# A change to a kernel

A Trainium2 kernel in Tile for eight cores. Each change is traced through the code before it is run; then its result is given, and at the end why.

## The inputs

From the reference program:

~~~python
D_MODEL = 1024
BATCH = 1
SEQ = 1024
DEPTH = 1
N_ATTN_HEADS = 8
ATTN_HEAD_DIM = 64
ATTN_WIDTH = N_ATTN_HEADS * ATTN_HEAD_DIM
N_REC_HEADS = 4
REC_HEAD_DIM = 128
REC_WIDTH = N_REC_HEADS * REC_HEAD_DIM
D_MIX = ATTN_WIDTH + REC_WIDTH
IN_COLS = 3 * ATTN_WIDTH + N_ATTN_HEADS + 4 * REC_WIDTH
SPLIT_POINTS = (ATTN_WIDTH, 2 * ATTN_WIDTH, 3 * ATTN_WIDTH,
                3 * ATTN_WIDTH + N_ATTN_HEADS,
                3 * ATTN_WIDTH + N_ATTN_HEADS + REC_WIDTH,
                3 * ATTN_WIDTH + N_ATTN_HEADS + 2 * REC_WIDTH,
                3 * ATTN_WIDTH + N_ATTN_HEADS + 3 * REC_WIDTH)
D_FF = 2816
CONV_WIDTH = 3
FOX_BLOCK = 128
HGRN_CHUNK = 64
LN_EPS = 1e-5
RMS_EPS = 1e-6
DEEPNORM_ALPHA = (2.0 * DEPTH) ** 0.25
DEEPNORM_BETA = (8.0 * DEPTH) ** -0.25
kernel_name = 'hybrid_fox_hgrn2_deepnorm'
_drawn_inputs = setup_float32
def setup_float32(seed: int = 0) -> dict:
    key = jax.random.key(0)
    ks = jax.random.split(key, 17)
    def nrm(k, shape, scale):
        return jax.random.normal(k, shape, jnp.float32) * scale
    col_scale = jnp.concatenate([
        jnp.ones((2 * ATTN_WIDTH,), jnp.float32),
        jnp.full((ATTN_WIDTH,), DEEPNORM_BETA, jnp.float32),
        jnp.ones((N_ATTN_HEADS + 2 * REC_WIDTH,), jnp.float32),
        jnp.full((REC_WIDTH,), DEEPNORM_BETA, jnp.float32),
        jnp.ones((REC_WIDTH,), jnp.float32)])
    return {
        'x': nrm(ks[0], (BATCH, SEQ, D_MODEL), 1.0),
        'ln_emb_g': 1.0 + nrm(ks[1], (D_MODEL,), 0.05),
        'ln_emb_b': nrm(ks[2], (D_MODEL,), 0.02),
        'w_in': nrm(ks[3], (DEPTH, D_MODEL, IN_COLS), D_MODEL ** -0.5) * col_scale,
        'fox_f_bias': 1.0 + nrm(ks[4], (DEPTH, N_ATTN_HEADS), 0.1),
        'fox_norm_g': 1.0 + nrm(ks[5], (DEPTH, ATTN_WIDTH), 0.05),
        'hgrn_lower_bounds': nrm(ks[6], (DEPTH, REC_WIDTH), 0.1),
        'hgrn_norm_g': 1.0 + nrm(ks[7], (DEPTH, REC_WIDTH), 0.05),
        'w_o': nrm(ks[8], (DEPTH, D_MIX, D_MODEL), D_MIX ** -0.5 * DEEPNORM_BETA),
        'ln_mix_g': 1.0 + nrm(ks[9], (DEPTH, D_MODEL), 0.05),
        'ln_mix_b': nrm(ks[10], (DEPTH, D_MODEL), 0.02),
        'w_up': nrm(ks[11], (DEPTH, D_MODEL, 2 * D_FF), D_MODEL ** -0.5 * DEEPNORM_BETA),
        'conv_w': nrm(ks[12], (DEPTH, CONV_WIDTH, 2 * D_FF), CONV_WIDTH ** -0.5),
        'conv_b': nrm(ks[13], (DEPTH, 2 * D_FF), 0.02),
        'w_down': nrm(ks[14], (DEPTH, D_FF, D_MODEL), D_FF ** -0.5 * DEEPNORM_BETA),
        'ln_ffn_g': 1.0 + nrm(ks[15], (DEPTH, D_MODEL), 0.05),
        'ln_ffn_b': nrm(ks[16], (DEPTH, D_MODEL), 0.02),
    }
def setup_float32(seed=0):
    import zlib
    import numpy as np
    out = dict(_drawn_inputs(seed))
    spreads = {}
    factors = {'fox_f_bias': 3.291,
     'fox_norm_g': 3.367,
     'hgrn_norm_g': 5.851,
     'ln_mix_b': 2.9,
     'conv_b': 8.0,
     'ln_ffn_b': 2.86}
    for name, (base, spread) in spreads.items():
        noise = np.random.default_rng([zlib.crc32(name.encode()), seed]).standard_normal(out[name].shape)
        drawn = base * np.exp(spread * noise) if base else spread * noise
        out[name] = __import__('jax').numpy.asarray(drawn.astype(out[name].dtype))
    for name, factor in factors.items():
        out[name] = (out[name] * factor).astype(out[name].dtype)
    return out
def setup_inputs():
    return {k: jnp.asarray(v).astype(jnp.bfloat16) for k, v in setup_float32(0).items()}
~~~

## The kernel

This version passes the check below. Parts that the changes do not touch are left out, as marked.

~~~python
from contextlib import ExitStack
import numpy as np
import ml_dtypes
from concourse import mybir, bass
from concourse.libnrt import PhysicalAddress, get_dma_mask_from_physical, logical_to_physical_core_id, TRN2_NUM_CORES_PER_NODE
from concourse.kernels.custom_comms.operand import DstId, remote_transfer
AF = mybir.ActivationFunctionType
ALU = mybir.AluOpType
AX = mybir.AxisListType
BF = mybir.dt.bfloat16
F32 = mybir.dt.float32
U8 = mybir.dt.uint8
# ... lines 13 to 18 left out
def _tables():
    bf = ml_dtypes.bfloat16
    p = np.arange(128)
    ident = np.eye(128, dtype=np.float32)
# ... lines 23 to 27 left out
    cf = np.concatenate([tri, np.ones((128, 128), np.float32)], axis=1)
# ... lines 29 to 37 left out
    for par in range(2):
        vmask[par][:, par * 64:par * 64 + 64] = 1
        vfill[par][:, (1 - par) * 64] = 1.0
    for r in range(8):
        par = r % 2
# ... lines 43 to 48 left out
def after(tc, inst, target, sync=True):
    cls = mybir.DependencyClass.Sync if sync else mybir.DependencyClass.NoSync
    tc.add_manual_dep(inst.ins, target.ins.name, mybir.DependencyInfo(cls, mybir.DependencyReason.DATA), reason="order")
def kernel(tc, ins, outs):
    nc = tc.nc
    V, S, T, P, D = nc.vector, nc.scalar, nc.tensor, nc.gpsimd, nc.sync
# ... lines 55 to 59 left out
    par = pid % 2
# ... lines 61 to 67 left out
    with tc.sbuf_pool(name="pers", bufs=1) as pp:
        wup = pp.tile([128, 8, 5632], BF, name="wup")
        wo = pp.tile([128, 8, 1024], BF, name="wo")
        xn = [pp.tile([128, 8, 4, 128], BF, name=f"xn{i}", tag=f"xn{i}") for i in range(2)]
        xr = pp.tile([128, 8, 132], BF, name="xr")
# ... lines 73 to 75 left out
        ctab = pp.tile([128, 4], F32, name="ctab")
        epst = pp.tile([128, 4], F32, name="epst")
        ident, mqk, mkq = cb[:, 0:128], cb[:, 128:256], cb[:, 256:384]
        ones_b, ones128, ones1024 = cb[:, 384:512], cb[:, 512:640], cb[:, 640:768]
# ... lines 80 to 84 left out
        with tc.sbuf_pool(name="ph1", bufs=1) as p1:
# ... lines 86 to 92 left out
            wr = [p1.tile([128, 8, 128], BF, name=f"wr{i}", tag=f"wr{i}") for i in range(4)]
            fbb = p1.tile([128, 1], BF, name="fbb")
            fb = p1.tile([128, 1], F32, name="fb")
            cf = p1.tile([128, 256], F32, name="cf")
            lmask = p1.tile([128, 3, 128], U8, name="lmask")
            vaug = p1.tile([128, 8, 128], BF, name="vaug")
# ... lines 99 to 107 left out
            with tc.psum_pool(name="ps0", bufs=1) as ps0:
# ... lines 109 to 132 left out
                for i in range(9):
                    wm = T.matmul(pwarm[:], lhsT=ident, rhs=xh[:, 0:512], start=True, stop=True)
# ... lines 135 to 138 left out
            gfox = p1.tile([128, 1], F32, name="gfox")
# ... lines 140 to 142 left out
            ka = p1.tile([128, 1024], BF, name="ka", tag="ka")
# ... lines 144 to 175 left out
            vrec = p1.tile([128, 4, 128], BF, name="vrec")
            silq = p1.tile([128, 512], BF, name="silq")
            kk = p1.tile([128, 512], BF, name="kk")
            gate = p1.tile([128, 512], BF, name="gate")
            lf = p1.tile([128, 8], F32, name="lf")
            zf = p1.tile([128, 8], F32, name="zf")
            fsend = [p1.tile([128, 8, 66], BF, name=f"fsend{i}") for i in range(2)]
            rsend = p1.tile([128, 8, 68], BF, name="rsend")
            x1T = pp.tile([128, 8, 132], BF, name="x1T")
            rrecv = pp.tile([128, 8, 68], BF, name="rrecv")
            frecv = [pp.tile([128, 8, 66], BF, name=f"frecv{i}") for i in range(2)]
            with tc.psum_pool(name="psA", bufs=1, reuse_waits="tile") as psA:
                BUFS = {"h": 2, "s1": 2, "s2": 2, "pO": 1, "sm": 1}
                def bank(tag, shape=(128, 512), dt=F32):
                    return psA.tile(list(shape), dt, name="bk_" + tag, tag=tag, bufs=BUFS[tag])
                def half_rows(k):
                    return xn[k // 4][:, bass.ds(par * 4, 4), k % 4, :]
# ... lines 193 to 206 left out
                order = ExitStack()
# ... lines 208 to 220 left out
                pr = [bank("h"), bank("h"), None]
                pq = [bank("s1"), bank("s1")]
                def proj(i, wi, kh_):
                    for k in range(kh_ * 4, kh_ * 4 + 4):
                        T.matmul(pr[i][:].rearrange("p (r s) -> p r s", r=4), lhsT=wr[wi][:, k, :], rhs=half_rows(k), start=k == 0, stop=k == 7)
# ... lines 226 to 231 left out
                s_f = p1.tile([128, 512], F32, name="s_f", tag="e_", bufs=2)
                e_q = p1.tile([128, 512], F32, name="e_q", tag="g_", bufs=2)
                eb = p1.tile([128, 4, 128], F32, name="eb")
                S.activation(e_f[:], pr[0][:], AF.Exp, scale=-1.0)
                V.tensor_scalar(e_f[:], e_f[:], 4.85e8, None, ALU.min)
                S.activation(e_q[:], pr[1][:], AF.Exp, scale=-1.0)
                V.tensor_scalar(e_q[:], e_q[:], 1e18, None, ALU.min)
                S.activation(Lf[:], e_f[:], AF.Ln, bias=1.0)
                V.tensor_tensor_scan(bpf, rmask[:].rearrange("p c t -> p (c t)"), Lf[:], 0.0, ALU.mult, ALU.add)
                S.activation(s_f[:], Lf[:], AF.Exp, scale=-1.0)
                S.activation(e_q[:], e_q[:], AF.Ln, bias=1.0)
                V.tensor_tensor(kk[:], e_f[:], s_f[:], ALU.mult)
                pvs = [bank("sm", (128, 4, 72)), bank("pO", (128, 4, 72))]
                for t in range(8):
                    for k in range(8):
                        T.matmul(pvs[t // 4][:, t % 4, :], lhsT=xn[k // 4][:, t, k % 4, :], rhs=wv[:, k, :], start=k == 0, stop=k == 7)
                for b in range(2):
                    V.tensor_scalar(zf[:, b * 4:b * 4 + 4], pvs[b][:, :, bass.ds(pid + 64, 1)].rearrange("p t o -> p (t o)"), fb[:, 0:1], None, ALU.add)
                az = p1.tile([128, 8], F32, name="az")
                V.scalar_tensor_tensor(az[:], zf[:], -1.0, zf[:], ALU.mult, ALU.min)
                S.activation(eb[:], bp[:], AF.Exp, scale=-1.0)
                S.activation(e_q[:], e_q[:], AF.Exp, scale=-1.0)
                S.activation(az[:], az[:], AF.Exp)
                pvr = bank("s2", (128, 4, 128))
                for st_ in range(4):
                    for k in range(8):
                        T.matmul(pvr[:, st_, :], lhsT=xn[k // 4][:, bass.ds(par * 4 + st_, 1), k % 4, :].rearrange("p o s -> p (o s)"), rhs=wr[2][:, k, :], start=k == 0, stop=k == 7)
                kh = p1.tile([128, 4, 128], BF, name="kh")
                d0 = p1.tile([128, 512], F32, name="D", tag="D", bufs=3)
                e0 = p1.tile([128, 512], BF, name="E", tag="E", bufs=4)
                q4 = silq[:].rearrange("p (c t) -> p c t", c=4)
                P.tensor_tensor(d0[:].rearrange("p (c t) -> p c t", c=4), bp[:], bp[:, :, 127:128].to_broadcast([128, 4, 128]), ALU.subtract)
                S.activation(e0[:], d0[:], AF.Exp)
                S.activation(az[:], az[:], AF.Ln, bias=1.0)
                V.tensor_tensor(silq[:], pr[1][:], e_q[:], ALU.mult)
                V.tensor_tensor(kh[:], kk[:].rearrange("p (c t) -> p c t", c=4), e0[:].rearrange("p (c t) -> p c t", c=4), ALU.mult)
                V.scalar_tensor_tensor(lf[:], zf[:], 0.0, az[:], ALU.min, ALU.subtract)
# ... lines 269 to 277 stand in the diff
                def qa_out(n):
                    S.activation(qa[0:64, n * 512:(n + 1) * 512], pq[n][0:64, :], AF.Copy, scale=0.125)
                def ka_out(n):
                    V.tensor_copy(ka[0:64, n * 512:(n + 1) * 512], pq[n][64:128, :])
                Mt, Ev = {}, {}
                def level_exp(li):
                    h = (64, 32, 16, 8)[li]
                    nb = 512 // (2 * h)
                    Dd = p1.tile([128, 512], F32, name="D", tag="D", bufs=3)
                    Ee = p1.tile([128, 512], BF, name="E", tag="E", bufs=4)
                    dv = Dd[:].rearrange("p (b t) -> p b t", b=nb)
                    Ev[li] = ev = Ee[:].rearrange("p (b t) -> p b t", b=nb)
                    bv = bpf.rearrange("p (b t) -> p b t", b=nb)
                    P.tensor_tensor(dv, bv, bv[:, :, h - 1:h].to_broadcast([128, nb, 2 * h]), ALU.subtract)
                    S.activation(ev[:, :, 0:h], dv[:, :, 0:h], AF.Exp)
                    S.activation(ev[:, :, h:2 * h], dv[:, :, h:2 * h], AF.Exp, scale=-1.0)
                def level_mul(li):
                    h = (64, 32, 16, 8)[li]
                    nb = 512 // (2 * h)
                    M = Mt[li] = p1.tile([128, 512], BF, name="M", tag="M", bufs=5)
                    mvw = M[:].rearrange("p (b t) -> p b t", b=nb)
                    V.tensor_tensor(mvw[:, :, 0:h], Ev[li][:, :, 0:h], kk[:].rearrange("p (b t) -> p b t", b=nb)[:, :, 0:h], ALU.mult)
                    V.tensor_tensor(mvw[:, :, h:2 * h], Ev[li][:, :, h:2 * h], silq[:].rearrange("p (b t) -> p b t", b=nb)[:, :, h:2 * h], ALU.mult)
                def level_mm(li):
                    h = (64, 32, 16, 8)[li]
                    M = Mt[li]
                    pl = Mt[li, "p"] = bank("h", (128, 4, 128))
                    for c in range(4):
                        T.matmul(pl[:, c, :], lhsT=M[:, c * 128:(c + 1) * 128], rhs=M[:, c * 128:(c + 1) * 128], start=True, stop=True)
                def level_put(li):
                    pl = Mt[li, "p"]
                    if li == 0:
                        S.copy(PT[0:64, :, 64:128], pl[0:64, :, 64:128])
                    elif li == 1:
                        S.copy(PT[0:32, :, 32:64], pl[0:32, :, 32:64])
                        S.copy(PT[64:96, :, 96:128], pl[64:96, :, 96:128])
                    else:
                        V.copy_predicated(PT[:], lmask[:, li - 2, :].unsqueeze(1).to_broadcast([128, 4, 128]), pl[:])
                dg = {}
                def diag8_d():
                    b8 = bpf.rearrange("p (b t) -> p b t", b=64)
                    dg["D"] = p1.tile([128, 512], F32, name="D", tag="D", bufs=3)
                    P.tensor_tensor(dg["D"][:].rearrange("p (b t) -> p b t", b=64), b8, b8[:, :, 3:4].to_broadcast([128, 64, 8]), ALU.subtract)
                def diag8_exp():
                    Eq = p1.tile([128, 512], BF, name="E", tag="E", bufs=4)
                    Ek = p1.tile([128, 512], BF, name="E", tag="E", bufs=4)
                    S.activation(Eq[:], dg["D"][:], AF.Exp, scale=-1.0)
                    S.activation(Ek[:], dg["D"][:], AF.Exp)
                    dg["E"] = Eq, Ek
                def diag8_mul():
                    Eq, Ek = dg["E"]
                    Qd = p1.tile([128, 512], BF, name="Qd", tag="M", bufs=5)
                    Kd = p1.tile([128, 512], BF, name="Kd", tag="M", bufs=5)
                    V.tensor_tensor(Qd[:], Eq[:], silq[:], ALU.mult)
                    V.tensor_tensor(Kd[:], Ek[:], kk[:], ALU.mult)
                    dg["M"] = Kd, Qd
                def diag8_mm():
                    Kd, Qd = dg["M"]
                    pl = Mt[4, "p"] = bank("h", (128, 4, 128))
# ... lines 337 to 359 stand in the diff
                ka_out(0)
                level_exp(3)
                khT = p1.tile([128, 4, 128], BF, name="khT")
                S.copy(khT[:], pkt[:])
                pcrs = [bank("s2"), bank("s2")]
                diag8_d()
# ... lines 366 to 400 stand in the diff
                def state_send():
                    with tc.collective(replica_groups=G, shared_outs=[Sall[:]], sems=1) as cc:
                        cc.remote_dma_broadcast_einops(Sall[:], Sb[:, 3, :], remote_sem=cc.sems[0], repeat="R p f -> S p R f")
                        cc.wait_inc(cc.sems[0], 16, acquire=[Sall[:]])
                    P.tensor_copy(Sb[:, 0:3, :], Sf[:])
                gT = p1.tile([128, 8, 132], BF, name="gT", tag="wr0")
                bT = p1.tile([128, 8, 132], BF, name="bT", tag="wr1")
                tapv = ctap[:].rearrange("p (j t) -> p j t", j=4)
                pwc = {}
                def vectors_mm():
                    pw = bank("sm", (128, 200), BF)
                    T.transpose(pw[:, 0:18], vr2[:], ident[0:18, 0:18])
                    T.transpose(pw[:, 24:112], tr0[:], ident[0:88, 0:88])
                    T.transpose(pw[:, 112:200], tr1[:], ident[0:88, 0:88])
                    pwc[0] = pw
                def vectors():
                    V.tensor_copy(cvec[:, 16:34], pwc[0][:, 0:18])
                    V.tensor_copy(ctap[:], pwc[0][:, 24:200])
                    V.tensor_tensor(gfox[:], cvec[:, 32:33], ctab[:, 0:1], ALU.mult)
                    V.tensor_scalar(tapv[:, :, 22:44], tapv[:, :, 22:44], 1.0 / ALPHA, None, ALU.mult)
                def ln_tables():
                    P.tensor_copy(gT[:], cvec[:, 16:24].unsqueeze(2).to_broadcast([128, 8, 132]))
                    P.tensor_copy(bT[:], cvec[:, 24:32].unsqueeze(2).to_broadcast([128, 8, 132]))
# ... lines 424 to 433 stand in the diff
                def gate2_():
                    S.activation(e_g[:], e_g[:], AF.Ln, bias=1.0)
                    S.activation(e_g[:], e_g[:], AF.Exp, scale=-1.0)
                def gate3():
                    V.tensor_tensor(gate[:], pr[2][:], e_g[:], ALU.mult)
                mx = p1.tile([128, 8, 2], F32, name="mx")
# ... lines 440 to 451 stand in the diff
                            T.matmul(pS[:, i * 128 - n0:w - n0], lhsT=ident, rhs=mqk, start=False, stop=True)
                        mxb[i].append(pS[:, 0:n1 - n0])
                def red(i):
                    for c, src in enumerate(mxb[i]):
                        V.tensor_reduce(mx[:, i, c:c + 1], src, AX.X, ALU.max)
                    V.tensor_reduce(mb[:, i:i + 1], mx[:, i, 0:len(mxb[i])], AX.X, ALU.max, negate=True)
                def row(i):
                    pm = bank("sm", (128, 128))
                    T.matmul(pm[0:1, :], lhsT=mb[:, i:i + 1], rhs=ident, start=True, stop=True)
                    S.copy(qa[96:97, i * 128:(i + 1) * 128], pm[0:1, :])
                def S_(i):
                    pr_ = p1.tile([128, 8, 128], BF, name="probs", tag="probs", bufs=3)
                    prb[i] = pr_
                    qsl = slice(i * 128, (i + 1) * 128)
                    sb_[i] = []
                    for c in range(0, i + 1, 4):
                        pS = bank("s2", (128, 4, 128))
                        js = range(c, min(c + 4, i + 1))
                        for j in js:
                            lastj = j == js[-1]
                            if j == i:
                                T.matmul(pS[:, j - c, :], lhsT=ident, rhs=mkq, start=j == c, stop=False, skip_group_check=True)
                            T.matmul(pS[:, j - c, :], lhsT=ka[:, j * 128:(j + 1) * 128], rhs=qa[:, qsl], start=j == c and j != i, stop=lastj, skip_group_check=True)
                        sb_[i].append((c, js[-1] + 1, pS))
                def ex(i):
# ... lines 477 to 512 stand in the diff
                def rec_mm(part):
                    if part == 0:
                        po = rec["po"] = bank("h", (128, 4, 128))
                        for c in range(4):
                            T.matmul(po[:, c, :], lhsT=vrec[:, c, :], rhs=PT[:, c, :], start=c == 0, stop=False, skip_group_check=True)
                            if c:
                                T.matmul(po[:, c, :], lhsT=Sb[:, c - 1, :], rhs=qh[:, c, :], start=False, stop=False, skip_group_check=True)
                    else:
                        T.matmul(rec["po"][:].rearrange("p c t -> p (c t)"), lhsT=Sx[:], rhs=qf[:].rearrange("p c t -> p (c t)"), start=False, stop=True, skip_group_check=True)
                def rec_sq():
                    rec["pof"] = rec["po"][:].rearrange("p c t -> p (c t)")
                    rec["sq"] = p1.tile([128, 512], BF, name="sq", tag="sq")
                    S.activation(rec["sq"][:], rec["pof"], AF.Square)
                def rec_ss():
                    rec["pss"] = bank("h")
                    T.matmul(rec["pss"][:], lhsT=ones128, rhs=rec["sq"][:], start=True, stop=True)
                def rec_act():
                    rr = p1.tile([128, 512], F32, name="rr", tag="e_", bufs=2)
                    rec["rrb"] = p1.tile([128, 512], BF, name="rrb")
                    S.activation(rr[:], rec["pss"][:], AF.Ln, bias=epst[:, 1:2])
                    S.activation(rec["rrb"][:], rr[:], AF.Exp, scale=-0.5)
                def rec_put():
                    rrb, pof = rec["rrb"], rec["pof"]
                    V.scalar_tensor_tensor(rrb[:], gate[:], cvec[:, 33:34], rrb[:], ALU.mult, ALU.mult)
# ... lines 537 to 664 stand in the diff
                for m in range(8):
                    mm = T.matmul(pst[:, 1, :], lhsT=ones1024, rhs=z2[:, m, :], start=False, stop=m == 7, skip_group_check=True)
                pwm = bank("s2")
                for i in range(12):
                    wm = T.matmul(pwm[:], lhsT=ident, rhs=kk[:], start=True, stop=True)
                    after(tc, wm, mm, sync=False)
                mub = p1.tile([128, 132], BF, name="mub", tag="sq")
                musq = p1.tile([128, 132], F32, name="musq", tag="e_", bufs=2)
                var = p1.tile([128, 132], F32, name="var", tag="e_", bufs=2)
                rsb = p1.tile([128, 132], BF, name="rsb", tag="og")
                S.activation(musq[:], pst[:, 0, :], AF.Square)
                V.tensor_copy(mub[:], pst[:, 0, :])
                V.tensor_tensor(var[:], pst[:, 1, :], musq[:], ALU.subtract)
                V.tensor_scalar(var[:], var[:], 0.0, None, ALU.max)
                S.activation(var[:], var[:], AF.Ln, bias=epst[:, 0:1])
                rsi = S.activation(rsb[:], var[:], AF.Exp, scale=-0.5)
                gel = S.preload_act_table_set("gelu_and_others")
                after(tc, gel, rsi, sync=False)
                V.tensor_tensor(z[:], z[:], mub[:].unsqueeze(1).to_broadcast([128, 8, 132]), ALU.subtract)
                V.tensor_tensor(z[:], z[:], gT[:], ALU.mult)
                for hh in range(2):
                    hs = slice(hh * 4, hh * 4 + 4)
                    V.tensor_tensor(z[:, hs, :], z[:, hs, :], rsb[:].unsqueeze(1).to_broadcast([128, 4, 132]), ALU.mult)
                    V.tensor_tensor(x1T[:, hs, :], z[:, hs, :], bT[:, hs, :], ALU.add)
        with tc.sbuf_pool(name="ph2", bufs=1, reuse_waits="tile") as p2:
# ... lines 690 to 692 left out
            load_up(6, gate2)
            nu = 7
            for i in range(11):
                load(wd[:, 2 * i:2 * i + 2, :], wdr[:, 2 * i:2 * i + 2, :], gate2)
                if i % 2 and nu < 11:
                    load_up(nu, gate2)
                    nu += 1
            load(gb[:, 0, :], ins["ln_ffn_g"][0].partition_broadcast(128), gate2)
# ... lines 701 to 708 left out
            with tc.psum_pool(name="psF", bufs=1) as psF:
# ... lines 710 to 779 left out
                with tc.collective(replica_groups=G, shared_outs=[g4[0][:], g4[1][:]], sems=4) as cc:
                    for arm in tc.SwitchCoreId([mybir.EngineType.Pool], n=4 * NODE):
# ... lines 782 to 785 left out
                        for i in (0, 1, 3, 2):
                            cc.remote_dma_fused([remote_transfer(dst_ids=[DstId(rid=arm.pa.rid, pnc=PhysicalAddress.from_phys(p0).pnc)], dma_engine_mask=m,
                                                                 remote_sem=cc.sems[i].sem, src=ob[:, i * 256:(i + 1) * 256], dst=g4[i // 2][:, i % 2, me, :])])
# ... lines 789 to 798 left out
~~~

## The check

Each version is built for the chip and then run in the instruction-level simulator with its race detector on. The run must end, and the outputs must be finite and agree with the reference within bounds. A version can fail by a data race, a semaphore race, a deadlock, NaN or inf, wrong values, a read of memory that it has not written, or a refusal by the build. The simulator fills memory that was never written with NaN and refuses most reads of bytes that still belong to an earlier tile. Tile gives a tile its slot at its first write; tiles of one tag take their slots in the order in which the code first writes them, while other ready work may be reordered; a deadlock over slots is found when the kernel is built. The race detector takes semaphore waits and drains, with what follows from them, as order. Queue order serves between TensorE's matmuls and transposes, except in the row-tile case below; on another engine it does not order a compute instruction's write after an earlier compute instruction's read, whatever the distance. It also counts as data races, when nothing orders them, two engines on one PSUM bank and 32-partition quadrant, reads included; two matmuls from different row tiles of one tiling mode into one bank and quadrant; and two Pool instructions in which different Q7 cores both read or both write the same 16 partitions, the cores being counted from each operand's start partition. A wait on an engine's compute instruction covers its earlier compute instructions. Most reads of SBUF or PSUM bytes last written under another tensor's name are refused, padding included.

## Change 1, to the kernel above

~~~diff
--- before.py
+++ after.py
@@ -269,9 +269,6 @@
                 lpre = p1.tile([128, 8], F32, name="lpre")
                 V.memset(lpre[:, 0:1], 0.0)
                 V.tensor_tensor_scan(lpre[:, 1:8], rmask[:, 0, 1:8], lf[:, 0:7], 0.0, ALU.mult, ALU.add)
-                pcs = bank("sm", (128, 8))
-                T.matmul(pcs[:], lhsT=cf[:, 0:128], rhs=lf[:], start=True, stop=False)
-                T.matmul(pcs[:], lhsT=cf[:, 128:256], rhs=lpre[:], start=False, stop=True)
                 def qk_proj(n, k0=0):
                     for k in range(k0, k0 + 4):
                         T.matmul(pq[n][:].rearrange("p (r s) -> p r s", r=4), lhsT=wqk[:, k, :], rhs=xn[k // 4][:, n * 4:n * 4 + 4, k % 4, :], start=k == 0, stop=k == 7)
@@ -337,23 +334,26 @@
                     for c in range(4):
                         T.matmul(pl[:, c, :], lhsT=Kd[:, c * 128:(c + 1) * 128], rhs=Qd[:, c * 128:(c + 1) * 128], start=True, stop=True)
                 level_exp(0)
-                V.tensor_copy(vaug[:, 0:4, bass.ds(par * 64, 64)], pvs[0][:, :, 0:64])
+                for b in range(2):
+                    V.tensor_copy(vaug[:, b * 4:b * 4 + 4, bass.ds(par * 64, 64)], pvs[b][:, :, 0:64])
+                qk_proj(0, 0)
+                pcs = bank("sm", (128, 8))
+                T.matmul(pcs[:], lhsT=cf[:, 0:128], rhs=lf[:], start=True, stop=False)
+                T.matmul(pcs[:], lhsT=cf[:, 128:256], rhs=lpre[:], start=False, stop=True)
+                qk_proj(0, 4)
                 c3 = p1.tile([128, 8, 3], BF, name="c3")
                 cr = p1.tile([128, 8], F32, name="cr")
+                level_mul(0)
                 V.tensor_scalar(c3[:, :, 0], pcs[:], -1.0, None, ALU.mult)
-                V.tensor_copy(vaug[:, 4:8, bass.ds(par * 64, 64)], pvs[1][:, :, 0:64])
+                V.tensor_copy(vrec[:], pvr[:])
                 V.scalar_tensor_tensor(cr[:], pcs[:], -1.0, c3[:, :, 0], ALU.mult, ALU.subtract)
-                V.tensor_copy(vrec[:], pvr[:])
-                V.tensor_copy(c3[:, :, 1], cr[:])
-                level_mul(0)
-                V.tensor_tensor(c3[:, :, 2], cr[:], c3[:, :, 1], ALU.subtract)
                 level_exp(1)
                 level_mul(1)
-                qk_proj(0, 0)
-                qk_proj(0, 4)
+                V.tensor_copy(c3[:, :, 1], cr[:])
                 level_exp(2)
+                level_mul(2)
+                V.tensor_tensor(c3[:, :, 2], cr[:], c3[:, :, 1], ALU.subtract)
                 qa_out(0)
-                level_mul(2)
                 pkt = bank("h", (128, 4, 128), BF)
                 for c in range(4):
                     T.transpose(pkt[:, c, :], kh[:, c, :], ident)
@@ -366,35 +366,33 @@
                 qh = p1.tile([128, 4, 128], BF, name="qh")
                 qf = p1.tile([128, 4, 128], BF, name="qf", tag="wqk")
                 ep = p1.tile([128, 4], F32, name="ep")
+                P.tensor_tensor(qh[:], q4, eb[:], ALU.mult)
                 for n in range(2):
                     qk_proj(1, n * 4)
-                    if n:
-                        qa_out(1)
                     for t in range(4 * n, 4 * n + 4):
                         T.matmul(pcrs[n][0:3, (t % 4) * 128:(t % 4 + 1) * 128], lhsT=c3[:, t, :], rhs=ident, start=True, stop=True)
-                    if n:
-                        S.copy(ka[64:67, 512:1024], pcrs[1][0:3, :])
-                    else:
+                    if n == 0:
                         V.tensor_copy(ka[64:67, 0:512], pcrs[0][0:3, :])
-                        level_mul(3)
-                        V.memset(ep[:, 0:1], 1.0)
-                        for c in range(1, 4):
-                            V.tensor_tensor(ep[:, c:c + 1], ep[:, c - 1:c], eb[:, c - 1, 127:128], ALU.mult)
-                P.tensor_tensor(qh[:], q4, eb[:], ALU.mult)
-                P.tensor_tensor(qf[:], qh[:], ep[:].unsqueeze(2).to_broadcast([128, 4, 128]), ALU.mult)
+                qa_out(1)
+                ka_out(1)
+                S.copy(ka[64:67, 512:1024], pcrs[1][0:3, :])
+                diag8_exp()
                 for i in range(4):
                     load(wo[:, 2 * i:2 * i + 2, :], wor[:, 2 * i:2 * i + 2, :], gate_act)
                 for g in range(6):
                     load_up(g, gate_act)
                 Sf = p1.tile([128, 3, 128], F32, name="Sf")
                 Sb = p1.tile([128, 4, 128], BF, name="Sb")
-                pU = bank("h", (128, 4, 128))
+                pUs = []
                 Sall = p1.tile([128, 8, 128], BF, name="Sall", tag="Lf")
                 Sx = p1.tile([128, 128], BF, name="Sx")
                 def state_mm():
+                    pU = bank("h", (128, 4, 128))
+                    pUs.append(pU)
                     for c in range(4):
                         T.matmul(pU[:, c, :], lhsT=khT[:, c, :], rhs=vrec[:, c, :], start=True, stop=True)
                 def state_sum():
+                    pU = pUs[0]
                     V.tensor_copy(Sf[:, 0, :], pU[:, 0, :])
                     for c in range(1, 4):
                         V.scalar_tensor_tensor(Sf[:, c, :] if c < 3 else Sb[:, 3, :], Sf[:, c - 1, :], eb[:, c, 127:128], pU[:, c, :], ALU.mult, ALU.add)
@@ -424,10 +422,11 @@
                     for tt in (gT, bT):
                         P.tensor_scalar(tt[:, :, 0:2], tt[:, :, 0:2], ctab[:, 3:4], None, ALU.mult)
                 e_g = p1.tile([128, 512], F32, name="e_g", tag="g_", bufs=2)
-                def gate_mm(kh_):
-                    if kh_ == 0:
+                def gate_mm(q):
+                    if q == 0:
                         pr[2] = bank("h")
-                    proj(2, 3, kh_)
+                    for k in (2 * q, 2 * q + 1):
+                        T.matmul(pr[2][:].rearrange("p (r s) -> p r s", r=4), lhsT=wr[3][:, k, :], rhs=half_rows(k), start=k == 0, stop=k == 7)
                 def gate1():
                     S.activation(e_g[:], pr[2][:], AF.Exp, scale=-1.0)
                     V.tensor_scalar(e_g[:], e_g[:], 1e18, None, ALU.min)
@@ -440,12 +439,12 @@
                 mb = p1.tile([128, 8], BF, name="mb")
                 pO, prb = {}, {}
                 mxb, rowb, sb_ = {}, {}, {}
-                def M_(i):
+                def M_(i, tag="s1"):
                     w = (i + 1) * 128
                     mxb[i] = []
                     for c in range(1 if w <= 512 else 2):
                         n0, n1 = c * 512, min(w, c * 512 + 512)
-                        pS = bank("s1")
+                        pS = bank(tag)
                         last = n1 == w
                         T.matmul(pS[:, 0:n1 - n0], lhsT=qa[:, i * 128:w], rhs=ka[:, n0:n1], start=True, stop=not last)
                         if last:
@@ -477,36 +476,46 @@
                     for c0, c1, pS in sb_[i]:
                         S.activation(prb[i][:, c0:c1, :], pS[:, 0:c1 - c0, :], AF.Exp)
                 def A_(i):
-                    first, last = i in (0, 7), i in (3, 4)
+                    first, last = i in (0, 7, 4), i in (3, 5, 4)
+                    b = 2 if i == 4 else i // 4
                     if first:
-                        pO[i // 4] = bank("pO")
+                        pO[b] = bank("pO" if b < 2 else "h")
                     for j in range(i + 1):
-                        T.matmul(pO[i // 4][:, (i % 4) * 128:(i % 4) * 128 + 128], lhsT=vaug[:, j, :], rhs=prb[i][:, j, :], start=first and j == 0, stop=last and j == i, skip_group_check=True)
+                        T.matmul(pO[b][:, (i % 4) * 128:(i % 4) * 128 + 128], lhsT=vaug[:, j, :], rhs=prb[i][:, j, :], start=first and j == 0, stop=last and j == i, skip_group_check=True)
                 sqf, og, rfb = {}, {}, {}
+                npss, rf = {}, {}
+                NC = (slice(0, 512), slice(128, 512), slice(0, 128))
+                sqf[0] = p1.tile([128, 512], BF, name="sqf", tag="sqf")
+                rfb[0] = p1.tile([128, 512], BF, name="rfb", tag="rfb")
                 def norm_sq(n):
-                    sqf[n] = p1.tile([128, 512], BF, name="sqf", bufs=1)
-                    S.activation(sqf[n][:], pO[n][:], AF.Square, scale=ctab[:, 1:2])
+                    S.activation(sqf[0][:, NC[n]], pO[n][:, NC[n]], AF.Square, scale=ctab[:, 1:2])
                     if n == 0:
                         og[n] = p1.tile([128, 512], BF, name="og", tag="og", bufs=1)
                         S.activation(og[n][:], pO[n][:], AF.Copy, scale=gfox[:, 0:1])
-                npss, rf = {}, {}
                 def norm_mm(n):
                     npss[n] = bank("s2")
-                    return T.matmul(npss[n][:], lhsT=ones_b, rhs=sqf[n][:], start=True, stop=True)
-                def norm_act(n):
-                    rf[n] = p1.tile([128, 512], F32, name="rf", tag="g_", bufs=2)
-                    rfb[n] = p1.tile([128, 512], BF, name="rfb", tag="rfb", bufs=1)
-                    S.activation(rf[n][:], npss[n][:], AF.Ln)
-                    S.activation(rfb[n][:], rf[n][:], AF.Exp, scale=-0.5)
+                    return T.matmul(npss[n][:, NC[n]], lhsT=ones_b, rhs=sqf[0][:, NC[n]], start=True, stop=True)
+                def norm_ln(n):
+                    if n < 2:
+                        rf[n] = p1.tile([128, 512], F32, name="rf", tag="g_", bufs=2)
+                    rf[2] = rf[n]
+                    S.activation(rf[n][:, NC[n]], npss[n][:, NC[n]], AF.Ln)
+                def norm_exp(n):
+                    S.activation(rfb[0][:, NC[n]], rf[n][:, NC[n]], AF.Exp, scale=-0.5)
                 def norm_out(n):
-                    dst, rv = fsend[n][:, :, 2:66], rfb[n][:].rearrange("p (s r) -> p s r", s=8)
+                    s0, s1 = NC[n].start // 64, NC[n].stop // 64
+                    fs = fsend[min(n, 1)]
+                    dst, rv = fs[:, s0:s1, 2:66], rfb[0][:, NC[n]].rearrange("p (s r) -> p s r", r=64)
                     if n == 0:
                         V.tensor_tensor(dst, og[n][:].rearrange("p (s r) -> p s r", s=8), rv, ALU.mult)
+                        V.tensor_copy(fs[:, 1:8, 0:2], fs[:, 0:7, 64:66])
+                        V.tensor_copy(fsend[1][:, 0, 0:2], fs[:, 7, 64:66])
                     else:
-                        V.scalar_tensor_tensor(dst, pO[n][:].rearrange("p (s r) -> p s r", s=8), gfox[:, 0:1], rv, ALU.mult, ALU.mult)
-                    V.tensor_copy(fsend[n][:, 1:8, 0:2], fsend[n][:, 0:7, 64:66])
-                    if n:
-                        V.tensor_copy(fsend[1][:, 0, 0:2], fsend[0][:, 7, 64:66])
+                        V.scalar_tensor_tensor(dst, pO[n][:, NC[n]].rearrange("p (s r) -> p s r", r=64), gfox[:, 0:1], rv, ALU.mult, ALU.mult)
+                    if n == 1:
+                        V.tensor_copy(fs[:, 3:8, 0:2], fs[:, 2:7, 64:66])
+                    if n == 2:
+                        V.tensor_copy(fs[:, 1:3, 0:2], fs[:, 0:2, 64:66])
                 rec = {}
                 def rec_sx():
                     P.tensor_scalar(Sx[:], Sall[:, bass.ds(h2 * 2, 1), :].rearrange("p o f -> p (o f)"), ctab[:, 2:3], None, ALU.mult)
@@ -537,128 +546,151 @@
                     V.tensor_tensor(rsend[:, :, 2:66], pof.rearrange("p (s r) -> p s r", s=8), rrb[:].rearrange("p (s r) -> p s r", s=8), ALU.mult)
                     V.tensor_copy(rsend[:, 1:8, 0:2], rsend[:, 0:7, 64:66])
                     V.tensor_copy(rsend[:, 0, 66:68], rsend[:, 7, 64:66])
-                vectors_mm()
-                vectors()
+                r2 = rrecv[:].rearrange("p (h o) f -> p h o f", o=2)
+                fp = [p1.tile([128, 4, 66], BF, name=f"fp{i}", tag=("wr2", "wr3")[i]) for i in range(2)]
+                pz = []
+                def wo_rec():
+                    pz.extend([bank("s1", (128, 3, 132)), bank("s1", (128, 3, 132)), bank("sm", (128, 3, 132))])
+                    for m in range(8):
+                        T.matmul(pz[m // 3][:, m % 3, :], lhsT=ident, rhs=xr[:, m, :], start=m % 3 == 0, stop=False, skip_group_check=True)
+                    for m in range(8):
+                        for j in range(4):
+                            T.matmul(pz[m // 3][:, m % 3, :], lhsT=wo[:, 4 + j, m * 128:(m + 1) * 128], rhs=r2[:, j, :, 0:66], start=False, stop=False, skip_group_check=True)
+                def fp_add(n):
+                    f2 = frecv[n][:].rearrange("p (h o) f -> p h o f", o=2)
+                    V.tensor_tensor(fp[n][:], f2[:, :, 0, :], f2[:, :, 1, :], ALU.add)
+                def wo_fox(n, m):
+                    for j in range(4):
+                        mm = T.matmul(pz[m // 3][:, m % 3, n * 66:n * 66 + 66], lhsT=wo[:, j, m * 128:(m + 1) * 128], rhs=fp[n][:, j, :], start=False, stop=n == 1 and m in (2, 5, 7) and j == 3, skip_group_check=True)
+                    return mm
+                def warm(k):
+                    pwm = bank("s2")
+                    for i in range(k):
+                        T.matmul(pwm[:], lhsT=ident, rhs=kk[:], start=True, stop=True)
                 level_mm(0)
+                level_mul(3)
+                level_mm(1)
+                level_put(0)
+                level_put(1)
+                V.memset(ep[:, 0:1], 1.0)
+                for c in range(1, 4):
+                    V.tensor_tensor(ep[:, c:c + 1], ep[:, c - 1:c], eb[:, c - 1, 127:128], ALU.mult)
+                P.tensor_tensor(qf[:], qh[:], ep[:].unsqueeze(2).to_broadcast([128, 4, 128]), ALU.mult)
+                M_(0)
+                M_(1, "pO")
                 state_mm()
-                M_(0)
-                M_(1)
-                level_put(0)
-                diag8_exp()
-                ka_out(1)
                 red(0)
                 row(0)
                 red(1)
-                level_mm(1)
-                level_put(1)
                 M_(2)
+                row(1)
+                S_(0)
+                M_(3)
+                red(2)
+                ex(0)
+                S_(1)
+                ex(1)
+                gate_mm(0)
+                red(3)
+                row(2)
+                gate_mm(1)
                 state_sum()
                 state_send()
-                S_(0)
-                row(1)
-                ex(0)
-                red(2)
-                M_(3)
-                S_(1)
-                ex(1)
-                level_mm(2)
-                row(2)
-                red(3)
-                level_put(2)
-                M_(7)
                 S_(2)
                 ex(2)
+                M_(7)
                 A_(0)
-                ln_tables()
                 row(3)
                 red(7)
-                diag8_mul()
-                A_(1)
+                gate_mm(2)
                 S_(3)
                 ex(3)
-                level_mm(3)
+                A_(1)
+                gate_mm(3)
+                diag8_mul()
+                gate1()
                 M_(6)
                 A_(2)
+                gate2_()
                 row(7)
                 red(6)
-                level_put(3)
-                diag8_mm()
+                level_mm(2)
+                level_put(2)
+                vectors_mm()
+                vectors()
                 A_(3)
+                gate3()
                 S_(7)
                 norm_sq(0)
                 ex(7)
+                rec_sx()
+                ln_tables()
                 M_(5)
                 row(6)
                 red(5)
+                level_mm(3)
+                level_put(3)
+                diag8_mm()
                 level_put(4)
-                gate_mm(0)
-                gate_mm(1)
-                gate1()
                 S_(6)
                 ex(6)
                 A_(7)
-                rec_sx()
+                M_(4)
+                row(5)
+                red(4)
+                norm_mm(0)
+                norm_ln(0)
+                norm_exp(0)
+                S_(5)
+                ex(5)
                 rec_mm(0)
-                M_(4)
-                red(4)
-                row(5)
-                gate2_()
                 rec_mm(1)
                 rec_sq()
-                gate3()
-                S_(5)
-                ex(5)
+                norm_out(0)
+                row(4)
                 A_(6)
                 rec_ss()
-                row(4)
+                A_(5)
                 rec_act()
                 S_(4)
+                norm_sq(1)
+                rec_put()
                 ex(4)
-                rec_put()
-                A_(5)
-                norm_mm(0)
-                norm_act(0)
-                A_(4)
-                norm_out(0)
-                norm_sq(1)
-                last_norm_mm = norm_mm(1)
-                norm_act(1)
-                norm_out(1)
-                order.close()
+                norm_mm(1)
+                norm_ln(1)
                 with tc.collective(replica_groups=G, shared_outs=[rrecv[:], frecv[0][:], frecv[1][:]], sems=3) as cc:
-                    for i, (rx, tx) in enumerate(((rrecv, rsend), (frecv[0], fsend[0]), (frecv[1], fsend[1]))):
+                    def send(i, rx, tx):
                         cc.remote_dma_broadcast_einops(rx[:], tx[:], remote_sem=cc.sems[i], rearrange="R p S f -> S p R f")
                         cc.wait_inc(cc.sems[i], 16, acquire=[rx[:]])
-                r2 = rrecv[:].rearrange("p (h o) f -> p h o f", o=2)
-                V.tensor_tensor(r2[:, :, 1, 0:2], r2[:, :, 1, 0:2], r2[:, :, 0, 66:68], ALU.add)
-                fp = [p1.tile([128, 4, 66], BF, name=f"fp{i}", tag=("wr2", "wr3")[i]) for i in range(2)]
+                    send(0, rrecv, rsend)
+                    send(1, frecv[0], fsend[0])
+                    A_(4)
+                    norm_sq(2)
+                    norm_exp(1)
+                    norm_mm(2)
+                    norm_ln(2)
+                    norm_exp(2)
+                    norm_out(1)
+                    V.tensor_tensor(r2[:, :, 1, 0:2], r2[:, :, 1, 0:2], r2[:, :, 0, 66:68], ALU.add)
+                    fp_add(0)
+                    norm_out(2)
+                    send(2, frecv[1], fsend[1])
+                wo_rec()
+                for m in range(8):
+                    wo_fox(0, m)
+                warm(4)
+                fp_add(1)
                 z = p1.tile([128, 8, 132], BF, name="z", tag="qa")
                 z2 = p1.tile([128, 8, 132], BF, name="z2", tag="ka")
-                pz = [bank("s1", (128, 3, 132)), bank("s1", (128, 3, 132)), bank("sm", (128, 3, 132))]
-                for m in range(8):
-                    T.matmul(pz[m // 3][:, m % 3, :], lhsT=ident, rhs=xr[:, m, :], start=m % 3 == 0, stop=False, skip_group_check=True)
-                for m in range(8):
-                    for j in range(4):
-                        T.matmul(pz[m // 3][:, m % 3, :], lhsT=wo[:, 4 + j, m * 128:(m + 1) * 128], rhs=r2[:, j, :, 0:66], start=False, stop=False, skip_group_check=True)
-                pwm = bank("h")
-                for i in range(8):
-                    wm = T.matmul(pwm[:], lhsT=ident, rhs=kk[:], start=True, stop=True)
-                    after(tc, wm, last_norm_mm, sync=False)
                 gate2 = None
-                for n in range(2):
-                    f2 = frecv[n][:].rearrange("p (h o) f -> p h o f", o=2)
-                    V.tensor_tensor(fp[n][:], f2[:, :, 0, :], f2[:, :, 1, :], ALU.add)
-                    for b in range(3):
-                        nm = 3 if b < 2 else 2
-                        m0 = b * 3
-                        for i in range(nm):
-                            for j in range(4):
-                                mm = T.matmul(pz[b][:, i, n * 66:n * 66 + 66], lhsT=wo[:, j, (m0 + i) * 128:(m0 + i + 1) * 128], rhs=fp[n][:, j, :], start=False, stop=n == 1 and i == nm - 1 and j == 3, skip_group_check=True)
-                                if n:
-                                    gate2 = gate2 or mm
-                        if n:
-                            V.tensor_copy(z[:, m0:m0 + nm, :], pz[b][:, 0:nm, :])
-                            S.activation(z2[:, m0:m0 + nm, :], z[:, m0:m0 + nm, :], AF.Square)
+                for b in range(3):
+                    m0, nm = b * 3, 3 if b < 2 else 2
+                    for i in range(nm):
+                        mm = wo_fox(1, m0 + i)
+                        gate2 = gate2 or mm
+                    V.tensor_copy(z[:, m0:m0 + nm, :], pz[b][:, 0:nm, :])
+                    S.activation(z2[:, m0:m0 + nm, :], z[:, m0:m0 + nm, :], AF.Square)
+                order.close()
                 pst = bank("h", (128, 2, 132))
                 for m in range(8):
                     T.matmul(pst[:, 0, :], lhsT=ones1024, rhs=z[:, m, :], start=m == 0, stop=False, skip_group_check=True)
~~~

### Trace

1. Hunks in order.
- Hunk 1 removes the early `pcs` (tag sm).
- Hunk 2 merges the `vaug` copies, puts `pcs` between the halves of `qk_proj(0)`, and interleaves level_mul/c3/vrec.
- Hunk 3 moves `qh`, `qa_out(1)`, `ka_out(1)` and `diag8_exp`, moves `ep`/`qf` out, and allocates `pU` inside `state_mm`.
- Hunk 4 makes `gate_mm` four quarters.
- Hunk 5 gives `M_` a tag.
- Hunk 6 sends attention block 4 to a third accumulator (tag h) and splits the fox norm by columns `NC`, with single `sqf`/`rfb` tiles.
- Hunk 7 reorders the schedule, puts compute inside the collective, splits the wo product into helpers, and closes `order` later.

2. Tag sm (1 buffer). First writes are now pvs[0], pcs, row 0, 1, 2, 3, 7, pw, row 6, 5, 4, pz[2]. `pvs[0]` is last read by the b=0 `vaug` copy, which precedes `pcs`. `lf` and `lpre` are written earlier. `pcs` is read by `c3[:, :, 0]` and `cr` before `row(0)`. pw is read by `vectors()` immediately after `vectors_mm()`, before `row(6)`. No holder waits on a later sm tile.

3. Tag pO (1 buffer). The order is pvs[1], `M_(1, "pO")`, pO[0], pO[1]. The b=1 `vaug` copy frees pvs[1]. `red(1)` reads M_1 before `A_(0)`. `norm_sq(0)` does both reads of pO[0] (Square and the og Copy) before `A_(7)`. `norm_out(0)` reads `og`, not PSUM, so nothing holds pO[0] past that point.

4. Tag h (2 buffers). The order is pr0, pr1, pkt, level 0, level 1, pU, pr[2], level 2, level 3, diag8, po, pss, pO[2], pst. Level 1 is written while level 0 is live; the second slot is pkt's, freed by the `khT` copy. pU follows both puts. pr[2] sits beside pU. Can level 2 get a slot while pr[2] is held until `gate3()`? Yes: `state_sum()` precedes it and frees pU. Level 2 is put before `gate3()`, and level 3 and diag8 come one after another, each put before the next needs its slot. po lives to `rec_put()`, pss to `rec_act()`; `A_(4)` is written after both, and pst takes the other bank.

5. Tags s1 and s2 (2 each).
- For s1: pq0, pq1, M0, M2, M3, then pairs for M7, M6, M5, M4, then pz0, pz1. `qa_out(1)` and `ka_out(1)` now precede M0. M3 reuses M0 after `red(0)`. M7 needs `red(2)` and `red(3)`, both earlier. Later pairs each follow the previous `red`.
- For s2: pvr, pcrs0, pcrs1, S0..S3, S7 pair, S6 pair, npss0, S5 pair, S4 pair, npss1, npss2, warm, then the last `pwm`. `vrec` frees pvr before pcrs1. `norm_ln(0)` frees npss0 before S5 needs two. `ex(4)` precedes npss1. There is no cycle.

6. SBUF tags.
- probs (3): ex order 0,1,2,3,7,6,5,4 against A order 0,1,2,3,7,6,5,4. `A_(0)` precedes ex3, A1 precedes ex7, A2 precedes ex6, A3 precedes ex5, A7 precedes ex4.
- E (4): e0, E0, E1, E2, then E3 on e0; Eq and Ek take E0 and E1, whose `level_mul` calls are earlier, while E3 stays live for the late `level_mul(3)`.
- M (5): M0..M3, Qd, and Kd on M0 after `level_mm(0)`.
- D (3): each tile's activations precede the reuse.
- g_: `e_g` ends at `gate3()`, ahead of rf0 and rf1.

7. Does `fp` with tag wr3 overwrite `wr[3]`, since its `tile()` call now precedes `gate_mm`? The slot is given at first write, which is `fp_add(1)` after the last `gate_mm(3)` read. Likewise fp[0] follows pvr, and qf (tag wqk) is written after `qk_proj(1, 4)`. The fp size, 528 bytes, is below the 2048 of wr.

8. Accumulators. `A_(7)` has start at j=0, columns 384:512; A6 and A5 use columns 256:384 and 128:256 with start False. The Trainium skill's PSUM page says the first matmul's flag clears the bits of the whole bank, so these overwrite and then accumulate. A5 stops at j=5. `A_(4)` has b=2, start at j=0 and stop at j=4, columns 0:128. `norm_sq(1)` reads only 128:512, and `norm_sq(2)` only 0:128 of pO[2]. No unwritten column is read.

9. Norm tiles. `norm_ln(0)` sets rf[2]=rf[0]; `norm_ln(1)` sets rf[2]=rf[1]; `norm_ln(2)` writes rf[1] columns 0:128, which `norm_exp(2)` reads. `norm_exp(1)` reads 128:512. The sqf and rfb overwrites are ordinary tracked accesses, each after the earlier reader in code. `rearrange(..., r=64)` gives s=8, 6, 2, matching dst slices 0:8, 2:8, 0:2.

10. Is `fsend[1]` complete at `send(2)`? Columns 2:66: rows 2..7 by out(1), rows 0..1 by out(2). Columns 0:2: row 0 by out(0), rows 3..7 by out(1), rows 1..2 by out(2) from rows 0..1. Complete, and each source row is written before its copy. `fsend[0]` columns 0:2 of row 0 are written in no printed line, before or after; that line is left out and the diff does not alter it.

11. Moved vectors. `cvec[:, 16:34]`, `gfox` and the taps are written at `vectors()`, before `norm_sq(0)` (gfox), `ln_tables()` and `rec_put()` (column 33). `ep` is written before qf and needs only `eb`. `c3[:, :, 2]` is written before the pcrs transposing matmuls. `qh` needs `silq` and `eb`, both earlier.

12. gate_mm. Quarters q=0..3 cover k=0,1 to 6,7; start at k=0, stop at k=7, and `gate1()` follows q=3. The other matmuls in between use other banks.

13. Collective. Each core sends 0 and 1, then vector work waits on their arrival (`r2` add, `fp_add(0)`) ahead of `norm_out(2)` and `send(2)`. Could cores wait on one another in a ring? Sends 0 and 1 need only local data, so every core reaches them; send 2 then needs only arrivals 0 and 1. The three semaphores stay separate, and each read of rrecv or frecv follows its `wait_inc(... acquire=[rx[:]])`. Whether the context's exit treats vector and tensor work inside it specially is in no printed line. The deferred `order.close()` has its opening left out; no printed line makes it harmful.

14. wo product. `pz` is allocated in `wo_rec()` after `red(4)` and `row(4)`. Each bank starts at m%3==0 and stops at m=2, 5, 7 for n=1. `z` (tag qa) and `z2` (tag ka) are written after S_4. `gate2` is still set to a matmul, and `last_norm_mm` has no remaining printed use. Operands obey the engine rules: `norm_out` takes one PSUM tensor, and Pool touches SBUF only.

15. Weighing: every slot chain closes, and the column splits cover what is read. The riskiest new access is the `r2` add inside the collective with `send(2)` still pending, closed by `cc.wait_inc(cc.sems[i], 16, acquire=[rx[:]])` before it. The remaining doubt is the unseen collective and `order` machinery. The forecast is that the version passes.

Verdict before the run: it passes the check (chance of passing: 77 in 100).

### Result

The version passed the check.

## Why change 1 passed

A near version deadlocked:

~~~text
concourse.bass_interp.DeadlockException: Deadlock detected!
Tile bk_sm_567 (needed by I-568, InstMatmult from kernel.py::456) is waiting for a slot of tag 'sm' of pool 'psA' (bufs=1); all of that tag's slots are held by bk_sm_542.
If the tiles on a line above must be live at the same time, raise bufs= for their tag or give some of them another tag.
Core 0, ins I-569, InstTensorCopy from kernel.py::457 deadlocked waiting for instruction I-568, InstMatmult from kernel.py::456 to complete in instruction I-569
Core 0, ins I-573, InstMatmult from kernel.py::303 deadlocked waiting for instruction I-568, InstMatmult from kernel.py::456 to start in instruction I-573
[cut]
~~~

From that version to this one:

~~~diff
--- before.py
+++ after.py
@@ -384,11 +384,14 @@
                 Sf = p1.tile([128, 3, 128], F32, name="Sf")
                 Sb = p1.tile([128, 4, 128], BF, name="Sb")
-                pU = bank("h", (128, 4, 128))
+                pUs = []
                 Sall = p1.tile([128, 8, 128], BF, name="Sall", tag="Lf")
                 Sx = p1.tile([128, 128], BF, name="Sx")
                 def state_mm():
+                    pU = bank("h", (128, 4, 128))
+                    pUs.append(pU)
                     for c in range(4):
                         T.matmul(pU[:, c, :], lhsT=khT[:, c, :], rhs=vrec[:, c, :], start=True, stop=True)
                 def state_sum():
+                    pU = pUs[0]
                     V.tensor_copy(Sf[:, 0, :], pU[:, 0, :])
                     for c in range(1, 4):
@@ -566,7 +569,8 @@
                         T.matmul(pwm[:], lhsT=ident, rhs=kk[:], start=True, stop=True)
                 level_mm(0)
-                vectors_mm()
                 level_mul(3)
+                level_mm(1)
                 level_put(0)
+                level_put(1)
                 V.memset(ep[:, 0:1], 1.0)
                 for c in range(1, 4):
@@ -579,8 +583,6 @@
                 row(0)
                 red(1)
-                level_mm(1)
                 M_(2)
                 row(1)
-                level_put(1)
                 S_(0)
                 M_(3)
@@ -615,9 +617,10 @@
                 level_mm(2)
                 level_put(2)
+                vectors_mm()
+                vectors()
                 A_(3)
                 gate3()
                 S_(7)
                 norm_sq(0)
-                vectors()
                 ex(7)
                 rec_sx()
~~~

The place that decides is tag `sm`, with `"sm": 1`. Its slot passes through `pvs[0]`, `pcs`, rows 0, 1, 2, 3, 7, then `pw`, then rows 6, 5, 4 and `pz[2]`. The placement that passed is `vectors_mm()` with `vectors()` directly after it, between `row(7)` and `row(6)`: the only reads of `pw` then need nothing from a later row.

The near version called `vectors_mm()` after `level_mm(0)`, and `vectors()` only after `norm_sq(0)`. So `pw` held the single slot while `row(0)` needed one. The message fits: numbering tiles and instructions in code order, with `pw` as 542, gives 567 to the tile of `row(0)`, so `bk_sm_567` is that tile and it waits for `bk_sm_542`, which is `pw`. I-569, the copy in `row(0)`, waits on matmul I-568. I-573, by the same count the first matmul of `level_mm(1)`, which there stood behind `row(0)`, waits for I-568 to start. The reads that would free `pw` need no row's data themselves, but in code they come after `norm_sq(0)`, and on VectorE after `red(2)`, whose `M_(2)` is written behind `row(0)` on TensorE.

The rule comes from the message and the check: tiles of one tag are first written in code order, and a cycle over slots is found at build. Lazy allocation of `pU` does not decide it, since a slot is given at first write.

On a chip. No chip run of this version is shown, and a pass in the simulator leaves that open.

The trace in hindsight. The forecast was right. Step 2 decided it: its `sm` order and "pw is read by `vectors()` immediately after `vectors_mm()`, before `row(6)`" are exactly what the near version lacked. Step 13 is false where it says that sends 0 and 1 need only local data: `rsend` goes back through `rec_put()`, `rec["po"]` and `Sx` to `Sall`, which the peers' `state_send()` fills. Its conclusion stands, because the state that is sent, `Sb[:, 3, :]`, needs none of these arrivals. Step 15 named the `r2` add as riskiest; that access is held by `acquire=[rx[:]]`, because a plain `wait_inc` holds this core's later accesses of those buffers. It does not itself hold `send(2)`; that send needs `norm_out(2)`, which is written on VectorE behind the `r2` add and `fp_add(0)` and so can wait for arrivals 0 and 1, as step 13 says. Steps 10 and 13 left doubts on unprinted lines (column 0:2 of row 0 of `fsend[0]`, the context exit, the opening of `order`); the pass settles these for the simulator only.

To carry over. When a schedule is reordered around a one-buffer PSUM tag, list that tag's first writes in code order and check that each tile's last read neither needs a later tile of the tag nor stands in its engine's order behind work that does.
